# A change to a kernel

A Trainium2 kernel in raw Bass. Each change is traced through the code before it is run; then its result is given, and at the end why.

## The inputs

From the reference program:

~~~python
D_MODEL = 1024
BATCH = 1
SEQ = 256
DEPTH = 1
MEM_LEN = 256
HEAD_DIM = 64
LRU_WIDTH = D_MODEL // 2
LRU_BLOCKS = 8
LRU_BLOCK_W = LRU_WIDTH // LRU_BLOCKS
CONV_W = 4
LRU_C = 8.0
MOBA_HEADS = 4
MOBA_WIDTH = MOBA_HEADS * HEAD_DIM
MOBA_BLOCK = 256
MOBA_TOPK = 3
Q_CHUNK = 128
MEM_HEADS = 4
MEM_WIDTH = MEM_HEADS * HEAD_DIM
MIX_WIDTH = LRU_WIDTH + MOBA_WIDTH + MEM_WIDTH
IN_WIDTH = 2 * LRU_WIDTH + 3 * MOBA_WIDTH + MEM_WIDTH
D_FF = ((8 * D_MODEL // 3 + 127) // 128) * 128
NORM_EPS = 1e-6
DEPTH_2 = 2
CONV_DIM = 512
CONV_WIDTH = 3
NSA_HEADS = 8
NSA_GROUPS = 2
HEADS_PER_GROUP = NSA_HEADS // NSA_GROUPS
ROT_DIM = HEAD_DIM // 4
ROPE_THETA = 500000.0
CMP_BLOCK = 32
CMP_STRIDE = 16
CMP_HIDDEN = 256
SLC_BLOCK = 64
N_SELECT = 16
WINDOW = 512
MEM_HEAD_DIM = 128
D_FF_2 = 2816
Q_BLOCK = 128
EPS = 1e-6
NEG = -1e30
BIG = 1e30
MIX_IN = 3 * CONV_DIM + NSA_HEADS * HEAD_DIM + 6 * NSA_GROUPS * HEAD_DIM + 3 * NSA_HEADS + MEM_HEADS * MEM_HEAD_DIM + 3 * D_MODEL
def setup_inputs(seed=0):
    out = dict(first_inputs(seed))
    for name, value in second_inputs(seed + 1).items():
        if name != "x":
            out[name + "_2"] = value
    return out
def setup_inputs(seed=0):
    import zlib
    import numpy as np
    out = dict(_drawn_inputs(seed))
    spreads = {}
    factors = {'ffn1_norm': 3.093,
     'mix_norm': 3.153,
     'mem_norm': 8.0,
     'lru_a_b': 55.08,
     'lru_x_b': 46.236,
     'moba_q_norm': 8.0,
     'moba_k_norm': 8.0,
     'mem_q_norm': 8.0,
     'mem_k_norm': 8.0,
     'ffn2_norm': 10.843,
     'mem_norm_2': 39.869,
     'cmp_pos_k_2': 64.0,
     'cmp_k_b1_2': 200.0,
     'cmp_v_b1_2': 200.0,
     'lru_conv_b': 4.967,
     'ffn1_norm_pre_2': 38.467,
     'ffn1_norm_post_2': 55.275,
     'mix_norm_post_2': 30.786,
     'cmp_pos_v_2': 8.0,
     'cmp_k_w1_2': 8.0,
     'cmp_k_w2_2': 8.0,
     'cmp_v_w1_2': 8.0,
     'cmp_v_w2_2': 8.0,
     'w_branch_nsa_2': 6.361,
     'ffn2_norm_pre_2': 44.349,
     'ffn2_norm_post_2': 64.0,
     'conv_w_2': 4.635,
     'w_branch_conv_2': 4.719}
    for name, (base, spread) in spreads.items():
        noise = np.random.default_rng([zlib.crc32(name.encode()), seed]).standard_normal(out[name].shape)
        drawn = base * np.exp(spread * noise) if base else spread * noise
        out[name] = __import__('jax').numpy.asarray(drawn.astype(out[name].dtype))
    for name, factor in factors.items():
        out[name] = (out[name] * factor).astype(out[name].dtype)
    return out
~~~

## The kernel

This version passes the check below. Parts that the changes do not touch are left out, as marked.

~~~python
from contextlib import ExitStack
import numpy as np
import concourse.bass as bass
from concourse import mybir
F32 = mybir.dt.float32
F32R = mybir.dt.float32r
I32 = mybir.dt.int32
ALU = mybir.AluOpType
ACT = mybir.ActivationFunctionType
AX_X = mybir.AxisListType.X
P = 128
T = 256
TT = T // P
D = 1024
KD = D // P
# ... lines 16 to 22 left out
HD = 64
MEM_HD = 128
LRU_TILES = 4
# ... lines 26 to 28 left out
CMP_BLOCK, CMP_STRIDE = 32, 16
N_CMP = T // CMP_STRIDE - 1
CMP_HIDDEN = 256
CMP_PAIRS = CMP_BLOCK // 2
GROUPS = 2
NSA_HEADS = 8
GATES = 3 * NSA_HEADS
ROT = 8
ROPE_THETA = 500000.0
UNIT = 2048
# ... lines 39 to 44 left out
B1_LRU_X, B1_QK, B1_VC, B1_LRU_G, B1_OUT = B1_MEM + 2, B1_MEM + 4, B1_MEM + 6, B1_MEM + 8, B1_MEM + 10
# ... lines 46 to 50 left out
L_KV, L_Q, L_KVS, L_QMEM, L_STEPS = L_CONV + 6, L_CONV + 7, L_CONV + 9, L_CONV + 11, L_CONV + 13
L_MERGE = [L_STEPS + k for k in (0, 3, 6, 7)] + [L_STEPS + k for k in range(8, 16)]
L_CMP = (L_STEPS + 1, L_STEPS + 4)
# ... lines 54 to 61 left out
F1_LRU_G = (16, 17)
F1_HEADS = {"q": 12, "k": 13, "mem_k": 14, "mem_q": 15}
F_MEMK, F_MEMV, F_CONV, F_KV, F_GATE, F_Q, F_GATE_T, F_KVS, F_QMEM, F_PLAIN = 0, 2, 4, 10, 11, 12, 14, 15, (17, 20), 18
F_MERGE = [21, 24, 29, 32] + list(range(34, 42))
F_CMP, F_HID, F_ROT, F_KCVC, F_FILLS = (22, 27), (26, 31), (23, 25, 28, 30), 33, 42
assert F1_FILLS % 3 == 0 and F_FILLS % 3 == 0
# ... lines 68 to 86 stand in the diff
    at = 0
    for name, width in widths:
        table[name] = (at, width)
        at += width
    return at
B1P_N = columns(B1P, [("a_w", 512), ("x_w", 512), ("conv_w", 16), ("conv_b", 4), ("a_b", 4), ("x_b", 4),
                      ("lam", 4), ("g_mem", 8), ("g_heads", 4)])
LP_N = columns(LP, [("gate_w", KD * GATES), ("k_w2", 256), ("v_w2", 128), ("k_b1", 2), ("v_b1", 2),
                    ("pos_k", 16), ("pos_v", 16), ("conv_w", 12), ("g_mem", 8)])
CONST = {}
CONST_N = columns(CONST, [("ident", P), ("causal", 384), ("zero", 1), ("cmp_mask", TT * 16),
                          ("cmp_valid", TT), ("inv_freq", ROT)])
ALIBI_N = 4 * 384
class Section:
    def __init__(self, layer=None):
        self.layer = layer
    def at(self, first, per_layer, k):
        return k if self.layer is None else self.layer * per_layer + (first + k)
# ... lines 105 to 110 left out
    def fill(self, f):
        return self.at(F1_FILLS, F_FILLS, f)
def wait(eng, sem, value):
    if not isinstance(value, int) or value > 0:
        eng.wait_ge(sem, value)
class Steps:
    def __init__(self, eng, sem, first, per_layer):
        self.eng, self.sem, self.totals = eng, sem, (first, per_layer)
    def enter(self, sec):
        self.sec, self.n = sec, 0
# ... lines 121 to 131 left out
class Job:
    def __init__(self, q, k, v, bias, scale, keys, causal, m, row, tile, first, last, factor=None):
        self.q, self.k, self.v, self.bias, self.scale = q, k, v, bias, scale
        self.keys, self.causal, self.m, self.row = keys, causal, m, row
        self.tile, self.first, self.last, self.factor = tile, first, last, factor
        self.key_tiles = -(-keys // P)
        self.tile_done = last and (m == P or row > 0)
    def width(self, i):
        return min(self.keys, P * (i + 1)) if self.causal else self.keys
    def rows(self, kt):
        return min(P, self.keys - P * kt)
    def span(self, kt):
        return P * kt if self.causal else 0
    def blocks(self):
        return [(kt, i, T * kt + P * i - self.span(kt))
                for kt in range(self.key_tiles) for i in range(TT) if P * i >= self.span(kt)]
    def pt_width(self):
        return T * self.key_tiles - sum(self.span(kt) for kt in range(self.key_tiles))
def build(nc, stream, b1_params, l_params, pre_in, post_in, x_in, mem1_in, mem2_in, pos_in, const_in, alibi_in, out):
    with ExitStack() as ctx:
# ... lines 152 to 159 left out
        def new(name, shape, dtype=F32):
            return place(name, shape, room(4 * int(np.prod(shape[1:]))), dtype)
        raw = new("raw", [P, RING, UNIT])
        hi = new("hi", [P, RING, UNIT], F32R)
        lo = new("lo", [P, RING, UNIT], F32R)
        x = new("x", [P, TT, D])
        r_scaled = room(8192)
# ... lines 167 to 175 stand in the diff
        memkT = place("memkT", [P, 4, T], r_memk)
        lru_y = place("lru_y", [P, LRU_TILES, T], r_memk)
        memv = new("memv", [P, TT, 512])
        r_big = room(24576)
        mem_in = place("mem_in", [P, TT, D], r_big)
        memT_hi = place("memT_hi", [P, KD, T], r_big + 8192, F32R)
        memT_lo = place("memT_lo", [P, KD, T], r_big + 16384, F32R)
        lru_in = place("lru_in", [P, LRU_TILES, T + CONV_W - 1], r_big)
        lru_xb = place("lru_xb", [P, LRU_TILES, T], r_big + 4160)
        lru_r = place("lru_r", [P, LRU_TILES, T], r_big + 4160 + 4096)
        lru_i = place("lru_i", [P, LRU_TILES, T], r_big + 4160 + 2 * 4096)
        lru_m = place("lru_m", [P, LRU_TILES, T], r_big)
        lru_a = place("lru_a", [P, LRU_TILES, T], r_big + 4160 + 3 * 4096)
# ... lines 189 to 191 left out
        merge = place("merge", [P, 3 * KD * T], r_big)
# ... lines 193 to 209 left out
        qT = place("qT", [P, 4, T], r_qT)
# ... lines 211 to 214 left out
        headT = place("headT", [P, 8, T], r_headT)
# ... lines 216 to 219 left out
        v_sb = new("v_sb", [P, TT, 2, P])
        r_prob = room(4096)
        prob = place("prob", [P, 2, TT, T], r_prob)
# ... lines 223 to 228 left out
        probT = place("probT", [P, 2, 512], r_pT)
# ... lines 230 to 237 left out
        hid = [new(f"hid{c}", [P, 2, GROUPS * N_CMP]) for c in range(2)]
        kcT = new("kcT", [P, GROUPS * N_CMP])
        vc = new("vc", [P, GROUPS, HD])
        gates = new("gates", [P, TT, GATES])
# ... lines 242 to 251 left out
        lam_t = new("lam_t", [P, 7, LRU_TILES])
# ... lines 253 to 261 left out
        ident = cst("ident")
        causal = cst("causal")
        cmp_mask = cst("cmp_mask").rearrange("p (i n) -> p i n", i=TT)
        def psum(name):
            return ctx.enter_context(nc.psum_tensor(name, [P, 4, 512], F32))
        acc = psum("acc")
        work = psum("work")
        def sem(name):
            return ctx.enter_context(nc.semaphore(name))
        landed = [sem(f"landed{s}") for s in range(RING)]
        hi_ready, lo_ready, unit_used = sem("hi_ready"), sem("lo_ready"), sem("unit_used")
        ident_loaded, x_loaded, mem_loaded = sem("ident_loaded"), [sem(f"x_loaded{i}") for i in range(TT)], sem("mem_loaded")
        tables_loaded, half_set = sem("tables_loaded"), sem("half_set")
        sq_ready, pow_asked, pow_ready = sem("sq_ready"), sem("pow_asked"), sem("pow_ready")
        xs_ready, xT_ready = sem("xs_ready"), sem("xT_ready")
        xhi_ready, xlo_ready = sem("xhi_ready"), sem("xlo_ready")
        pre_loaded, post_loaded = sem("pre_loaded"), sem("post_loaded")
        silu_ready, h_ready = sem("silu_ready"), sem("h_ready")
        hThi_ready, hTlo_ready = sem("hThi_ready"), sem("hTlo_ready")
        sum0_ready, sum1_ready = sem("sum0_ready"), sem("sum1_ready")
        ysq_ready, x_ready = sem("ysq_ready"), sem("x_ready")
# ... lines 283 to 289 stand in the diff
                                                      sem("lam_ready"))
        xb_ready, lru_a_ready, m2_ready, mult_ready, lruy_ready, lruhi_ready = (
            sem("xb_ready"), sem("lru_a_ready"), sem("m2_ready"), sem("mult_ready"), sem("lruy_ready"),
            sem("lruhi_ready"))
        lrulo_ready, gelu_ready = sem("lrulo_ready"), sem("gelu_ready")
        gwhi_ready, gwlo_ready = sem("gwhi_ready"), sem("gwlo_ready")
        hi_piece = sem("hi_piece")
        conv_ready, convhi_ready, convlo_ready = sem("conv_ready"), sem("convhi_ready"), sem("convlo_ready")
        rot_ready, cmpx_ready, cmphi_ready, cmplo_ready = (sem("rot_ready"), sem("cmpx_ready"),
                                                           sem("cmphi_ready"), sem("cmplo_ready"))
        br_half, gate_ready = sem("br_half"), sem("gate_ready")
        br_read, merged_ready = sem("br_read"), sem("merged_ready")
        mhi_ready, mlo_ready = sem("mhi_ready"), sem("mlo_ready")
        stored = sem("stored")
# ... lines 304 to 311 stand in the diff
                    return headT[HD * (h % 2):HD * (h % 2) + HD, 2 * kind + h // 2, :]
                made = []
                for h in range(4):
                    made.append(Job(
                        q=lambda i, h=h: head(0, h)[:, P * i:P * i + P], k=lambda n, h=h: head(1, h)[:, 0:n],
                        v=lambda kt, h=h: v_sb[:, kt, h // 2, HD * (h % 2):HD * (h % 2) + HD],
                        bias=lambda i, n, h=h: alibi[:, h, P * i:P * i + n], scale=HD ** -0.5, keys=T,
                        causal=True, m=HD, row=HD * (h % 2), tile=h // 2, first=True, last=True))
                for h in range(4):
                    made.append(Job(
                        q=lambda i, h=h: head(2, h)[:, P * i:P * i + P], k=lambda n, h=h: head(3, h)[:, 0:n],
                        v=lambda kt, h=h: memv[:, kt, T + HD * h:T + HD * h + HD],
                        bias=lambda i, n: cst("zero").to_broadcast([P, n]), scale=HD ** -0.5, keys=T,
                        causal=False, m=HD, row=HD * (h % 2), tile=2 + h // 2, first=True, last=True))
                return made
            made = []
            for h in range(4):
                made.append(Job(
                    q=lambda i, h=h: qmemT[:, h, P * i:P * i + P], k=lambda n, h=h: memkT[:, h, 0:n],
# ... lines 331 to 357 stand in the diff
            b = 2 if t < 4 else 1
            return br_hi[b][:, t % 4, :], br_lo[b][:, t % 4, :]
# ... lines 360 to 383 left out
        def _(sp):
            def load(sec, n, at, trip=0, static=False):
                wait(sp, lo_ready, sec.unit(n - RING + 1) + trip * RING)
# ... lines 387 to 456 left out
        def _(act):
            def split_high(sec, n, trip=0):
                s = n % RING
                wait(act, unit_used, sec.unit(n - RING + 1) + trip * RING)
                act.wait_ge(landed[s], sec.landed(n) + trip * 16)
                nc.scalar.activation(hi[:, s, :], raw[:, s, :], ACT.Copy).then_inc(hi_ready, 1)
            def high_piece(sec, n, begin, end):
                s = n % RING
                if begin == 0:
                    act.wait_ge(unit_used, sec.unit(n - RING + 1))
                    act.wait_ge(landed[s], sec.landed(n))
                nc.scalar.activation(hi[:, s, begin:end], raw[:, s, begin:end], ACT.Copy).then_inc(hi_ready if end == UNIT else hi_piece, 1)
            def load_pre(sec, r):
                row = r if sec.layer is None else sec.layer * 3 + (3 + r)
# ... lines 471 to 485 left out
            def mem_high(sec, r, gain):
                act.wait_ge(xT_ready, sec.at(16, 16, 4 + r + 1))
                for c in range(2):
                    kt = 2 * r + c
                    ins = nc.scalar.activation(memT_hi[:, kt, :], work[:, 2 + r % 2, T * c:T * c + T], ACT.Copy,
                                               scale=gain[:, kt:kt + 1])
                ins.then_inc(xhi_ready, 1)
            def ffn(sec, u0, k, begin=None, mem_gain=None, more=True):
# ... lines 494 to 523 left out
                nc.scalar.activation(hT_last[0].rearrange("p f t -> p (f t)"), h_sb, ACT.Copy).then_inc(hThi_ready, 1)
# ... lines 525 to 542 left out
            def copy_out(bank, dst, func=ACT.Copy):
                nc.scalar.activation(dst, bank, func).then_inc(evac_done, 1)
            def pair(tile, w):
                return tile[:, 2 * w:2 * w + 2, :].rearrange("p c t -> p (c t)")
            def exps(sec, n, job):
                for i in range(TT):
                    act.wait_ge(scored, sec.at(2 * JOBS[0], 2 * JOBS[1], 2 * n + i + 1))
                    p = prob[:, n % 2, i, 0:job.width(i)]
                    nc.scalar.activation(p, p, ACT.Exp, bias=soft[:, n % 2, 0, i:i + 1], scale=-1.0,
# ... lines 552 to 562 stand in the diff
            load_pre(sec, 0)
            act.dma_start(const[:, P:CONST_N], const_in[:, P:CONST_N]).then_inc(tables_loaded, 16)
# ... lines 565 to 593 left out
            nc.scalar.activation(lam_t[:, 1, :], lam_t[:, 0, :], ACT.Exp).then_inc(lam_exp, 1)
            for w in range(2):
                bank = by_unit(sec, F1_LRU_X + w, B1_LRU_X + w)
                nc.scalar.activation(lru_in[:, 2 * w:2 * w + 2, CONV_W - 1:], bank.rearrange("p (c t) -> p c t", c=2),
                                     ACT.Copy).then_inc(evac_done, 1)
# ... lines 599 to 604 left out
            for i in range(TT):
                bank = by_unit(sec, F1_VC + i, B1_VC + 1)
                nc.scalar.activation(v_sb[:, i, :, :].rearrange("p s n -> p (s n)"), bank[:, 0:T], ACT.Copy)
                nc.scalar.activation(heads1[:, i, 8:12, :].rearrange("p h d -> p (h d)"), bank[:, T:2 * T],
                                     ACT.Copy).then_inc(evac_done, 1)
            for w in range(4):
                bank = by_small(sec, F1_GATE + w, S1_GATE + w)
                dst, bias = (lru_r, b1p("a_b")) if w < 2 else (lru_i, b1p("x_b"))
# ... lines 613 to 615 left out
                ins.then_inc(evac_done, 1)
            def head_out(name):
                kind = HEADS[name]
                nc.scalar.activation(pair(headT, kind), by_small(sec, F1_HEADS[name], S1_HEADS[name]), ACT.Copy,
                                     scale=b1p("g_heads")[:, kind:kind + 1]).then_inc(evac_done, 1)
            for name in ("q", "k", "mem_k"):
                head_out(name)
# ... lines 623 to 645 stand in the diff
            act.wait_ge(evac_done, F1_FILLS)
            nc.scalar.activation(lru_g, lru_g, ACT.Gelu_apprx_tanh).then_inc(gelu_ready, 1)
            split_high(sec, B1_OUT + 3)
            act.wait_ge(lruy_ready, 1)
            nc.scalar.activation(mix_hi[:, 0:LRU_TILES, :], lru_y, ACT.Copy).then_inc(lruhi_ready, 1)
            split_high(sec, B1_OUT + 4)
# ... lines 652 to 660 left out
            with act.Fori(0, LAYERS) as layer:
# ... lines 662 to 720 left out
                for c in range(2):
                    nc.scalar.activation(cmp_hi[c], cmp_x[c].rearrange("p m g n -> p m (g n)"), ACT.Copy).then_inc(cmphi_ready, 1)
# ... lines 723 to 731 left out
                def step_work(kind, k):
# ... lines 733 to 739 left out
                    elif kind == "hid":
# ... lines 741 to 744 left out
                        ins.then_inc(evac_done, 1)
                    elif kind == "rot":
                        copy_out(by_small(sec, F_ROT[k], S_ROT[k]), pair(headT, k))
                    else:
                        bank = by_small(sec, F_KCVC, S_KCVC)
                        nc.scalar.activation(kcT, bank[:, 0:GROUPS * N_CMP], ACT.Copy)
                        copy_out(bank[0:N_CMP, T:T + GROUPS * HD], vc[0:N_CMP, :, :].rearrange("p g d -> p (g d)"))
                def sigmoid(b):
                    g = merge[:, KD * T * b:KD * T * (b + 1)]
# ... lines 754 to 785 stand in the diff
                sigmoid(BRANCHES[2])
                for w in range(3, 6):
                    split_high(sec, L_BR + w + 2)
                for c in range(4):
                    act.wait_ge(merged_ready, layer * 4 + c + 1)
                    nc.scalar.activation(pair(merged_hi, c), pair(merged, c), ACT.Copy).then_inc(mhi_ready, 1)
# ... lines 792 to 803 left out
        def _(dve):
# ... lines 805 to 809 left out
            def low_piece(sec, n, begin, end, count):
                s = n % RING
                if end == UNIT:
                    dve.wait_ge(hi_ready, sec.unit(n + 1))
                else:
                    dve.wait_ge(hi_piece, sec.at(*PIECES, count))
                ins = nc.vector.tensor_tensor(lo[:, s, begin:end], raw[:, s, begin:end], hi[:, s, begin:end].bitcast(F32), ALU.subtract)
                if end == UNIT:
                    ins.then_inc(lo_ready, 1)
# ... lines 819 to 916 left out
            def score(sec, n, job):
                dve.wait_ge(qk_ready, sec.at(*JOBS, n + 1))
                nc.vector.memset(soft[:, n % 2, 2, :], 0.0)
# ... lines 920 to 926 stand in the diff
                dve.wait_ge(exp_ready, sec.at(2 * JOBS[0], 2 * JOBS[1], 2 * n + 2))
                step.link(nc.vector.reciprocal(soft[:, n % 2, 2, :], soft[:, n % 2, 1, :]))
                for i in range(TT):
                    p = prob[:, n % 2, i, 0:job.width(i)]
                    if job.factor is None:
                        ins = nc.vector.tensor_scalar(p, p, soft[:, n % 2, 2, i:i + 1], None, ALU.mult)
                    else:
                        ins = nc.vector.tensor_scalar(p, p, soft[:, n % 2, 2, i:i + 1], job.factor(i), ALU.mult, ALU.mult)
                    ins.then_inc(p_ready, 1)
            def low_tile(sec, job):
                if job.tile_done:
                    dve.wait_ge(tile_hi, sec.at(*TILES, job.tile + 1))
                    high, low = tile_dst(sec, job.tile)
                    nc.vector.tensor_tensor(low, tile_bank(job.tile), high.bitcast(F32), ALU.subtract).then_inc(tile_lo, 1)
# ... lines 941 to 949 left out
            def begin():
# ... lines 951 to 953 left out
                nc.vector.tensor_scalar(lam_t[:, 2, :], lam, -1.0, 0.0, ALU.mult, ALU.max).then_inc(lam_asked, 1)
                nc.vector.tensor_tensor(lam_t[:, 0, :], lam, lam_t[:, 6, :], ALU.min).then_inc(lam_asked, 1)
# ... lines 956 to 982 left out
            for half in range(2):
                split_low(sec, B1_LRU_X + half + 3)
                dve.wait_ge(evac_done, F1_LRU_X + half + 1)
# ... lines 986 to 1005 left out
            dve.wait_ge(evac_done, F1_QK + 2)
# ... lines 1007 to 1009 left out
            head_scaled(6, 0, 8)
            split_low(sec, B1_VC + 3)
# ... lines 1012 to 1030 stand in the diff
                    dve.wait_ge(lru_a_ready, c + 1)
                    step.link(nc.vector.tensor_tensor(lru_y[:, c, :], lru_a[:, c, :], lru_a[:, c, :], ALU.mult))
# ... lines 1033 to 1043 stand in the diff
            step.after(xi)
            step.link(nc.vector.tensor_tensor(lru_xb, lru_xb, lru_r, ALU.mult))
            for c in range(LRU_TILES):
                ins = nc.vector.tensor_tensor_scan(lru_m[:, c, :], lru_a[:, c, :], lru_xb[:, c, :], 0.0, ALU.mult, ALU.add)
            step.link(ins)
            dve.wait_ge(gelu_ready, 1)
            nc.vector.tensor_tensor(lru_y, lru_m, lru_g, ALU.mult).then_inc(lruy_ready, 1)
# ... lines 1051 to 1079 left out
            with dve.Fori(0, LAYERS) as layer:
# ... lines 1081 to 1136 left out
                dve.wait_ge(evac_done, sec.fill(F_GATE_T + 1))
# ... lines 1138 to 1156 left out
                def step_work(kind, k):
                    if kind == "merge":
                        split_low(sec, L_MERGE[k] + 2)
# ... lines 1160 to 1188 stand in the diff
                    dve.wait_ge(mhi_ready, layer * 4 + c + 1)
                    c2 = slice(2 * c, 2 * c + 2)
                    nc.vector.tensor_tensor(merged_lo[:, c2, :], merged[:, c2, :], merged_hi[:, c2, :].bitcast(F32),
                                            ALU.subtract).then_inc(mlo_ready, 1)
                for w in range(6):
# ... lines 1194 to 1200 stand in the diff
                    dve.wait_ge(gate_ready, layer * 3 + b + 1)
                    for k in range(2):
# ... lines 1203 to 1236 left out
        def _(pe):
# ... lines 1238 to 1253 left out
            def bank_free(sec, f, trip=0):
                wait(pe, evac_done, sec.fill(f - 2) + trip * 3)
# ... lines 1256 to 1262 left out
            def rows(sec, n, f, a=(xT_hi, xT_lo)):
                for half in range(2):
                    rows_unit(sec, n, f, half, a)
# ... lines 1266 to 1288 left out
            def channels(sec, n, f, trip=0, a=(xT_hi, xT_lo), begin=0, end=2 * KD):
                if begin == 0:
                    bank_free(sec, f, trip)
                    parts_ready(sec, n, trip)
                last = channel_steps(work[:, f % 3, :], n, a, begin, end)
                if end == 2 * KD:
                    last.then_inc(unit_used, 1)
# ... lines 1296 to 1378 left out
            def output(sec, n, a, ready, first=0):
# ... lines 1380 to 1385 left out
                for i in range(TT):
                    for c in range(2):
                        if i == 0 and c == 1:
                            parts_ready(sec, n + 3)
                        last = rows_half(n + 2 + c, 1 - first, i, acc[:, 2 * i + c, :], *a, first, ready if (c, i) == (0, 0) else None)
                        if (i, c) == (0, 1):
# ... lines 1392 to 1425 stand in the diff
            x_transposed(sec, 0)
            ffn(sec, B1_FFN1, 0, 0, mem=True)
# ... lines 1428 to 1445 left out
            def head_turn(name):
                kind = HEADS[name]
                transposes(sec, F1_HEADS[name], lambda c, i: heads1[:, i, 4 * kind + 2 * c:4 * kind + 2 * c + 2, :].rearrange("p h d -> p (h d)"))
            pe.wait_ge(heads_ready, 2)
            for name in ("q", "k", "mem_k"):
# ... lines 1451 to 1471 stand in the diff
                elif kt == KD - 1:
                    pe.wait_ge(tile_lo, jobs[-1].tile + 1)
                elif kt == 0:
                    pe.wait_ge(lrulo_ready, 1)
            output(sec, B1_OUT, (mix_hi, mix_lo), mixed_ready, first=1)
            x_transposed(sec, 3)
            ffn(sec, B1_FFN2, 1, F1_FILLS)
            with pe.Fori(0, LAYERS) as layer:
# ... lines 1480 to 1501 left out
                pe.wait_ge(evac_done, sec.fill(F_GATE + 1))
# ... lines 1503 to 1530 left out
                def compressed_out():
                    k_w2, v_w2 = (lp(name).rearrange("p (t d) -> p t d", t=2) for name in ("k_w2", "v_w2"))
                    pe.wait_ge(evac_done, sec.fill(F_HID[1] + 1))
# ... lines 1534 to 1543 left out
                def step_work(kind, k):
                    if kind == "merge":
                        channels(sec, L_MERGE[k], F_MERGE[k])
                    elif kind == "cmp":
                        compressed(k)
                    elif kind == "hid":
                        hidden(k)
                    elif kind == "rot":
                        pe.wait_ge(rot_ready, layer + 1)
                        if k == 1:
                            bank_free(sec, F_HID[0])
                        transposes(sec, F_ROT[k], lambda c, i: rot[:, i, 4 * k + 2 * c:4 * k + 2 * c + 2, :].rearrange("p h d -> p (h d)"))
                    else:
                        compressed_out()
                assert F_HID[0] - 2 > F_CMP[0] and F_ROT[3] + 1 >= F_HID[1] - 2 > F_CMP[1]
                operands = {0: F_QMEM[1] + 1, FIRST_NSA: F_ROT[3] + 1, FIRST_NSA + 2: F_KCVC + 1}
# ... lines 1560 to 1579 stand in the diff
                        pe.wait_ge(br_read, layer * 12 + (2 * w - 2))
                    parts_ready(sec, n)
# ... lines 1582 to 1587 left out
                            last.then_inc(br_half, 1)
                    last.then_inc(unit_used, 1)
# ... lines 1590 to 1596 stand in the diff
                pe.wait_ge(tile_lo, sec.at(*TILES, TILES[1]))
                branch(4)
# ... lines 1599 to 1629 left out
def ffn_units(w_in, w_out):
# ... lines 1631 to 1636 left out
    order = list(into[0])
# ... lines 1638 to 1640 left out
def output_units(w, first=0):
# ... lines 1642 to 1647 left out
    for name, value in fields.items():
        at, n = table[name]
# ... lines 1650 to 1656 left out
        at = 64 * (n % 2)
        t[at:at + 64, n // 2, at:at + 64] = w[n]
    return t
def constants():
    q = np.arange(P)
    made = np.zeros((P, CONST_N), np.float32)
    def put(name, value):
        at, n = CONST[name]
# ... lines 1665 to 1734 left out
~~~

## The check

Each version is built for the chip and then run in the instruction-level simulator with its race detector on. The run must end, and the outputs must be finite and agree with the reference within bounds. A version can fail by a data race, a semaphore race, a deadlock, NaN or inf, wrong values, a read of memory that it has not written, or a refusal by the build. The simulator fills memory that was never written with NaN and refuses most reads of bytes that still belong to an earlier tile.

## Change 1, to the kernel above

~~~diff
--- before.py
+++ after.py
@@ -68,19 +68,19 @@
 S1_GATE, S1_SMALL = 0, 8
 S1_HEADS = {"q": 4, "k": 5, "mem_k": 6, "mem_q": 7}
 S_GATE, S_GATE_T, S_PLAIN, S_ROT, S_HID, S_KCVC, S_SMALL = 0, 1, 2, (4, 5, 7, 8), (6, 9), 10, 11
-STEP_WORK = {0: (("cmp", 0),),
-             1: (("rot", 0), ("merge", 1), ("rot", 1), ("hid", 0)),
-             2: (("cmp", 1), ("rot", 2), ("merge", 2), ("rot", 3)),
-             3: (("hid", 1), ("merge", 3)),
-             4: (("kcvc", 0),)}
+STEP_WORK = {0: (("cmp", 0), ("rot", 0), ("merge", 1), ("rot", 1), ("hid", 0)),
+             1: (("cmp", 1), ("rot", 2), ("merge", 2), ("rot", 3), ("hid", 1), ("merge", 3)),
+             2: (("kcvc", 0),)}
 HEADS = {"q": 0, "k": 1, "mem_q": 2, "mem_k": 3}
-FIRST_NSA = 4
-CONV_STEP = 6
+FIRST_NSA = 2
+CONV_STEP = 3
 CONV_FREE = 8
-def merge_part(n):
-    h, b = divmod(n - FIRST_NSA, 3)
-    cuts = (0, 6, 11, 2 * KD)
-    return (4 + h, cuts[b], cuts[b + 1]) if n >= FIRST_NSA else None
+def merge_parts(p):
+    if p < FIRST_NSA:
+        return ()
+    t, b = divmod(p - FIRST_NSA, 3)
+    first = 4 + 2 * t
+    return (((first, 0, 11),), ((first, 11, 2 * KD), (first + 1, 0, 6)), ((first + 1, 6, 2 * KD),))[b]
 BRANCHES = (0, 2, 1)
 B1P, LP = {}, {}
 def columns(table, widths):
@@ -167,9 +167,9 @@
         xs = place("xs", [P, TT, D], r_scaled)
         heads1 = place("heads1", [P, TT, 16, HD], r_scaled)
         rot = place("rot", [P, TT, 16, HD], r_scaled)
+        params = new("params", [P, max(B1P_N, LP_N)])
         xT_hi = new("xT_hi", [P, KD, T], F32R)
         xT_lo = new("xT_lo", [P, KD, T], F32R)
-        params = new("params", [P, max(B1P_N, LP_N)])
         pre = new("pre", [P, D])
         post = new("post", [P, D])
         r_memk = room(4096)
@@ -283,7 +283,7 @@
         small_ready, evac_done = sem("small_ready"), sem("evac_done")
         qk_ready, scored, exp_ready, p_ready = sem("qk_ready"), sem("scored"), sem("exp_ready"), sem("p_ready")
         pT_ready, pT_copied = sem("pT_ready"), sem("pT_copied")
-        tile_ready, tile_hi, tile_lo = sem("tile_ready"), sem("tile_hi"), sem("tile_lo")
+        values_done, tile_hi, tile_lo = sem("values_done"), sem("tile_hi"), sem("tile_lo")
         trig_asked, trig_ready = sem("trig_asked"), sem("trig_ready")
         dve_step, pool_step = sem("dve_step"), sem("pool_step")
         heads_ready, lam_asked, lam_exp, lam_ready = (sem("heads_ready"), sem("lam_asked"), sem("lam_exp"),
@@ -304,8 +304,9 @@
         block = ctx.enter_context(nc.Block())
         POWS = (10, 13)
         JOBS = (8, 28)
+        PAIRS = (4, 14)
         TILES = (4, 8)
-        PIECES = (6, 2 * NSA_HEADS)
+        PIECES = (2, NSA_HEADS)
         def jobs_of(sec):
             if sec.layer is None:
                 def head(kind, h):
@@ -331,27 +332,34 @@
                     v=lambda kt, h=h: memv[:, kt, MEM_HD * h:MEM_HD * h + MEM_HD],
                     bias=lambda i, n: cst("zero").to_broadcast([P, n]), scale=MEM_HD ** -0.5, keys=T, causal=False,
                     m=MEM_HD, row=0, tile=h, first=True, last=True))
-            for h in range(NSA_HEADS):
+            def nsa(h, s):
                 g, pair, row = h // (NSA_HEADS // GROUPS), h // 2, HD * (h % 2)
                 rows = slice(row, row + HD)
                 common = dict(scale=HD ** -0.5, m=HD, row=row, tile=4 + pair)
-                for s in range(2):
-                    made.append(Job(
-                        q=lambda i, rows=rows, pair=pair: headT[rows, pair, P * i:P * i + P],
-                        k=lambda n, rows=rows, g=g, s=s: headT[rows, 4 + 2 * s + g, 0:n],
-                        v=lambda kt, g=g, s=s: v_sb[:, kt, s, HD * g:HD * g + HD],
+                if s < 2:
+                    return Job(
+                        q=lambda i: headT[rows, pair, P * i:P * i + P],
+                        k=lambda n: headT[rows, 4 + 2 * s + g, 0:n],
+                        v=lambda kt: v_sb[:, kt, s, HD * g:HD * g + HD],
                         bias=lambda i, n: causal[:, P * i:P * i + n], keys=T, causal=True,
                         first=s == 0, last=False,
-                        factor=lambda i, h=h, s=s: gates[:, i, 3 * h + 1 + s:3 * h + 2 + s], **common))
-                made.append(Job(
-                    q=lambda i, rows=rows, pair=pair: qT[rows, pair, P * i:P * i + P],
-                    k=lambda n, rows=rows, g=g: kcT[rows, N_CMP * g:N_CMP * g + n],
-                    v=lambda kt, g=g: vc[0:N_CMP, g, :], bias=lambda i, n: cmp_mask[:, i, 0:n], keys=N_CMP,
+                        factor=lambda i: gates[:, i, 3 * h + 1 + s:3 * h + 2 + s], **common)
+                return Job(
+                    q=lambda i: qT[rows, pair, P * i:P * i + P],
+                    k=lambda n: kcT[rows, N_CMP * g:N_CMP * g + n],
+                    v=lambda kt: vc[0:N_CMP, g, :], bias=lambda i, n: cmp_mask[:, i, 0:n], keys=N_CMP,
                     causal=False, first=False, last=True,
-                    factor=lambda i, h=h: gates[:, i, 3 * h:3 * h + 1], **common))
+                    factor=lambda i: gates[:, i, 3 * h:3 * h + 1], **common)
+            for t in range(NSA_HEADS // 2):
+                for s in range(3):
+                    made += [nsa(2 * t, s), nsa(2 * t + 1, s)]
             return made
+        def pair_of(p):
+            return (2 * p, 2 * p + 1)
+        def score_bank(n):
+            return work[:, 3, :] if n % 4 == 3 else acc[:, n % 4, :]
         def tile_bank(t):
-            return (acc, work)[t % 2][:, 3, 0:T]
+            return acc[:, 3, T * (t % 2):T * (t % 2) + T]
         def tile_dst(sec, t):
             if sec.layer is None:
                 return mix_hi[:, 4 + t, :], mix_lo[:, 4 + t, :]
@@ -552,11 +560,12 @@
                                          accum_out=soft[:, n % 2, 1, i:i + 1]).then_inc(exp_ready, 1)
             def copy_pT(sec, n, job):
                 act.wait_ge(pT_ready, sec.at(*JOBS, n + 1))
+                wait(act, values_done, sec.at(*PAIRS, n // 2))
                 r, w = job.rows(0), job.pt_width()
-                nc.scalar.activation(probT[0:r, n % 2, 0:w], acc[0:r, 2, 0:w], ACT.Copy).then_inc(pT_copied, 1)
-            def high_tile(sec, job):
+                nc.scalar.activation(probT[0:r, n % 2, 0:w], score_bank(n)[0:r, 0:w], ACT.Copy).then_inc(pT_copied, 1)
+            def high_tile(sec, n, job):
                 if job.tile_done:
-                    act.wait_ge(tile_ready, sec.at(*TILES, job.tile + 1))
+                    act.wait_ge(values_done, sec.at(*PAIRS, n // 2 + 1))
                     nc.scalar.activation(tile_dst(sec, job.tile)[0], tile_bank(job.tile), ACT.Copy).then_inc(tile_hi, 1)
             sec = Section()
             act.dma_start(ident, const_in[:, 0:P]).then_inc(ident_loaded, 16)
@@ -623,23 +632,26 @@
             act.wait_ge(lam_ready, 1)
             act.wait_ge(evac_done, F1_GATE + 2)
             jobs = jobs_of(sec)
-            exps(sec, 0, jobs[0])
-            for n, job in enumerate(jobs):
-                if n + 1 < len(jobs):
-                    exps(sec, n + 1, jobs[n + 1])
-                if n == 0:
+            for p in range(len(jobs) // 2):
+                for n in pair_of(p):
+                    exps(sec, n, jobs[n])
+                if p == 0:
                     head_out("mem_q")
-                if n < LRU_TILES:
-                    nc.scalar.activation(lru_a[:, n, :], lru_r[:, n, :], ACT.Exp, scale=lam_t[:, 5, n:n + 1])
-                    nc.scalar.activation(lru_m[:, n, :], lru_r[:, n, :], ACT.Tanh, scale=lam_t[:, 6, n:n + 1]).then_inc(lru_a_ready, 1)
-                g, q = divmod(n, 4)
-                if q == 3:
+                if p < LRU_TILES // 2:
+                    for c in (2 * p, 2 * p + 1):
+                        nc.scalar.activation(lru_a[:, c, :], lru_r[:, c, :], ACT.Exp, scale=lam_t[:, 5, c:c + 1])
+                        nc.scalar.activation(lru_m[:, c, :], lru_r[:, c, :], ACT.Tanh, scale=lam_t[:, 6, c:c + 1]).then_inc(lru_a_ready, 1)
+                g, q = divmod(p, 2)
+                if q == 1:
                     copy_out(by_unit(sec, F1_LRU_G[g], B1_LRU_G + g), pair(lru_g, g))
-                copy_pT(sec, n, job)
-                high_piece(sec, B1_OUT + g, UNIT // 4 * q, UNIT // 4 * (q + 1))
-                if n:
-                    high_tile(sec, jobs[n - 1])
-            high_tile(sec, jobs[-1])
+                for n in pair_of(p):
+                    copy_pT(sec, n, jobs[n])
+                high_piece(sec, B1_OUT + g, UNIT // 2 * q, UNIT // 2 * (q + 1))
+                if p:
+                    for n in pair_of(p - 1):
+                        high_tile(sec, n, jobs[n])
+            for n in pair_of(p):
+                high_tile(sec, n, jobs[n])
             split_high(sec, B1_OUT + 2)
             act.wait_ge(m2_ready, 1)
             nc.scalar.activation(lru_r, lru_m, ACT.Sqrt).then_inc(mult_ready, 1)
@@ -754,32 +766,31 @@
                     nc.scalar.activation(g, g, ACT.Sigmoid).then_inc(gate_ready, 1)
                 jobs = jobs_of(sec)
                 step_work("merge", 0)
-                exps(sec, 0, jobs[0])
-                for n, job in enumerate(jobs):
-                    if n + 1 < len(jobs):
-                        exps(sec, n + 1, jobs[n + 1])
-                    for kind, k in STEP_WORK.get(n, ()):
+                for p in range(len(jobs) // 2):
+                    for n in pair_of(p):
+                        exps(sec, n, jobs[n])
+                    for kind, k in STEP_WORK.get(p, ()):
                         step_work(kind, k)
-                    if merge_part(n):
-                        w, begin, end = merge_part(n)
+                        if (p, kind, k) == (0, "hid", 0):
+                            split_high(sec, L_CMP[1] + 2)
+                    for w, begin, end in merge_parts(p):
                         if end == 2 * KD:
                             if w == CONV_FREE:
                                 act.wait_ge(convlo_ready, layer + 1)
                             merge_out(w)
-                    if n == CONV_STEP:
+                        high_piece(sec, L_MERGE[w] + 2, P * begin, P * end)
+                    if p == CONV_STEP:
                         nc.scalar.activation(br_hi[0], conv_y, ACT.Copy).then_inc(convhi_ready, 1)
-                    copy_pT(sec, n, job)
-                    if merge_part(n):
-                        w, begin, end = merge_part(n)
-                        high_piece(sec, L_MERGE[w] + 2, P * begin, P * end)
-                    if n:
-                        high_tile(sec, jobs[n - 1])
-                    if n == 1:
-                        split_high(sec, L_CMP[1] + 2)
+                    for n in pair_of(p):
+                        copy_pT(sec, n, jobs[n])
+                    if p:
+                        for n in pair_of(p - 1):
+                            high_tile(sec, n, jobs[n])
                 act.wait_ge(evac_done, sec.fill(F_FILLS))
                 sigmoid(BRANCHES[0])
                 split_high(sec, L_BR + 2)
-                high_tile(sec, jobs[-1])
+                for n in pair_of(p):
+                    high_tile(sec, n, jobs[n])
                 split_high(sec, L_BR + 3)
                 sigmoid(BRANCHES[1])
                 split_high(sec, L_BR + 4)
@@ -920,7 +931,7 @@
                 for i in range(TT):
                     w = job.width(i)
                     nc.vector.tensor_tensor_reduce(
-                        out=prob[:, n % 2, i, 0:w], in0=acc[:, n % 2, T * i:T * i + w], in1=job.bias(i, w),
+                        out=prob[:, n % 2, i, 0:w], in0=score_bank(n)[:, T * i:T * i + w], in1=job.bias(i, w),
                         scale=-job.scale, scalar=BIG, op0=ALU.add, op1=ALU.min,
                         accum_out=soft[:, n % 2, 0, i:i + 1]).then_inc(scored, 1)
             def normalise(sec, n, job):
@@ -1012,19 +1023,17 @@
             dve.wait_ge(evac_done, F1_VC + 2)
             head_roots(8, 4)
             head_scaled(7, 8, 4)
-            def out_low(n):
-                u, q = divmod(n, 4)
-                low_piece(sec, B1_OUT + u, UNIT // 4 * q, UNIT // 4 * (q + 1), 3 * u + q + 1)
+            def out_low(p):
+                u, q = divmod(p, 2)
+                low_piece(sec, B1_OUT + u, UNIT // 2 * q, UNIT // 2 * (q + 1), u + 1)
             jobs = jobs_of(sec)
             dve.wait_ge(tables_loaded, 48)
-            score(sec, 0, jobs[0])
-            normalise(sec, 0, jobs[0])
-            for n, job in enumerate(jobs):
-                if n + 1 < len(jobs):
-                    score(sec, n + 1, jobs[n + 1])
-                    normalise(sec, n + 1, jobs[n + 1])
-                if 1 <= n <= LRU_TILES:
-                    c = n - 1
+            for p in range(len(jobs) // 2):
+                for n in pair_of(p):
+                    score(sec, n, jobs[n])
+                for n in pair_of(p):
+                    normalise(sec, n, jobs[n])
+                for c in (2 * p, 2 * p + 1) if p < LRU_TILES // 2 else ():
                     if c == 0:
                         dve.wait_ge(evac_done, F1_GATE + 4)
                     xi = step.mark(nc.vector.tensor_tensor(lru_xb[:, c, :], lru_xb[:, c, :], lru_i[:, c, :], ALU.mult))
@@ -1033,11 +1042,14 @@
                     ins = nc.vector.scalar_tensor_tensor(lru_m[:, c, :], lru_y[:, c, :], 1.0, lru_m[:, c, :], ALU.add, ALU.mult)
                     if c == LRU_TILES - 1:
                         ins.then_inc(m2_ready, 1)
-                if n:
-                    out_low(n - 1)
-                    low_tile(sec, jobs[n - 1])
-            out_low(len(jobs) - 1)
-            low_tile(sec, jobs[-1])
+                if p > 1:
+                    for n in pair_of(p - 2):
+                        low_tile(sec, jobs[n])
+                if p:
+                    out_low(p - 1)
+            out_low(p)
+            for n in pair_of(p - 1) + pair_of(p):
+                low_tile(sec, jobs[n])
             split_low(sec, B1_OUT + 2)
             dve.wait_ge(mult_ready, 1)
             step.link(nc.vector.memset(lru_r[:, :, 0:1], 1.0))
@@ -1160,29 +1172,27 @@
                     elif kind == "cmp":
                         for half in range(2):
                             split_low(sec, L_CMP[k] + half + 2)
-                def merge_low(n):
-                    w, begin, end = merge_part(n)
-                    h, b = divmod(n - FIRST_NSA, 3)
-                    low_piece(sec, L_MERGE[w] + 2, P * begin, P * end, 2 * h + b + 1)
+                def merge_low(p):
+                    for w, begin, end in merge_parts(p):
+                        low_piece(sec, L_MERGE[w] + 2, P * begin, P * end, w - 4 + 1)
                 jobs = jobs_of(sec)
                 step_work("merge", 0)
-                score(sec, 0, jobs[0])
-                normalise(sec, 0, jobs[0])
-                for n, job in enumerate(jobs):
-                    if n + 1 < len(jobs):
-                        score(sec, n + 1, jobs[n + 1])
-                    for kind, k in STEP_WORK.get(n, ()):
+                for p in range(len(jobs) // 2):
+                    for n in pair_of(p):
+                        score(sec, n, jobs[n])
+                    for n in pair_of(p):
+                        normalise(sec, n, jobs[n])
+                    if p > 1:
+                        for n in pair_of(p - 2):
+                            low_tile(sec, jobs[n])
+                    for kind, k in STEP_WORK.get(p, ()):
                         step_work(kind, k)
-                    if merge_part(n - 1):
-                        merge_low(n - 1)
-                    if n == CONV_STEP + 1:
+                    merge_low(p)
+                    if p == CONV_STEP + 1:
                         dve.wait_ge(convhi_ready, layer + 1)
                         nc.vector.tensor_tensor(br_lo[0], conv_y, br_hi[0].bitcast(F32), ALU.subtract).then_inc(convlo_ready, 1)
-                    if n + 1 < len(jobs):
-                        normalise(sec, n + 1, jobs[n + 1])
-                    if n:
-                        low_tile(sec, jobs[n - 1])
-                merge_low(len(jobs) - 1)
+                for n in pair_of(p - 1):
+                    low_tile(sec, jobs[n])
                 partial = []
                 gate = merge.rearrange("p (b c t) -> p b c t", b=3, c=KD)
                 def merged_low(c):
@@ -1194,7 +1204,8 @@
                     split_low(sec, L_BR + w + 2)
                     b, half = w // 2, w % 2
                     if w == 1:
-                        low_tile(sec, jobs[-1])
+                        for n in pair_of(p):
+                            low_tile(sec, jobs[n])
                     if w == 5:
                         merged_low(0)
                         merged_low(1)
@@ -1392,34 +1403,41 @@
                             last.then_inc(sum0_ready, 1)
                         elif i == 1:
                             last.then_inc(unit_used, 1)
-            def scores(sec, n, job):
-                if n >= 2:
-                    pe.wait_ge(scored, sec.at(2 * JOBS[0], 2 * JOBS[1], 2 * n - 2))
-                for i in range(TT):
-                    w = job.width(i)
-                    last = nc.tensor.matmul(acc[:, n % 2, T * i:T * i + w], job.q(i), job.k(w), start=True, stop=True)
-                last.then_inc(qk_ready, 1)
-            def turn(sec, n, job):
-                pe.wait_ge(p_ready, sec.at(2 * JOBS[0], 2 * JOBS[1], 2 * n + 2))
-                if n >= 1:
-                    pe.wait_ge(pT_copied, sec.at(*JOBS, n))
-                for kt, i, at in job.blocks():
-                    r = job.rows(kt)
-                    last = nc.tensor.transpose(acc[0:r, 2, at:at + P], prob[:, n % 2, i, P * kt:P * kt + r], ident)
-                last.then_inc(pT_ready, 1)
-            def values(sec, n, job):
-                pe.wait_ge(pT_copied, sec.at(*JOBS, n + 1))
-                if job.first and job.tile >= 2:
-                    pe.wait_ge(tile_lo, sec.at(*TILES, job.tile - 1))
-                at = 0
-                for kt in range(job.key_tiles):
-                    r, span = job.rows(kt), job.span(kt)
-                    y = tile_bank(job.tile)[job.row:job.row + job.m, span:T]
-                    last = nc.tensor.matmul(y, job.v(kt), probT[0:r, n % 2, at:at + T - span],
-                                            start=job.first and kt == 0, stop=job.last and kt == job.key_tiles - 1)
-                    at += T - span
-                if job.tile_done:
-                    last.then_inc(tile_ready, 1)
+            def scores(sec, p, jobs):
+                a, b = pair_of(p)
+                if p >= 2:
+                    pe.wait_ge(pT_copied, sec.at(*JOBS, b - 3))
+                for i in range(TT):
+                    for n in (a, b):
+                        job = jobs[n]
+                        w = job.width(i)
+                        last = nc.tensor.matmul(score_bank(n)[:, T * i:T * i + w], job.q(i), job.k(w), start=True, stop=True)
+                        if i == TT - 1:
+                            last.then_inc(qk_ready, 1)
+            def turn(sec, p, jobs):
+                for n in pair_of(p):
+                    job = jobs[n]
+                    pe.wait_ge(p_ready, sec.at(2 * JOBS[0], 2 * JOBS[1], 2 * n + 2))
+                    for kt, i, at in job.blocks():
+                        r = job.rows(kt)
+                        last = nc.tensor.transpose(score_bank(n)[0:r, at:at + P], prob[:, n % 2, i, P * kt:P * kt + r], ident)
+                    last.then_inc(pT_ready, 1)
+            def value(job, n, kt):
+                r, span = job.rows(kt), job.span(kt)
+                at = sum(T - job.span(k) for k in range(kt))
+                y = tile_bank(job.tile)[job.row:job.row + job.m, span:T]
+                return nc.tensor.matmul(y, job.v(kt), probT[0:r, n % 2, at:at + T - span],
+                                        start=job.first and kt == 0, stop=job.last and kt == job.key_tiles - 1)
+            def values(sec, p, jobs):
+                a, b = pair_of(p)
+                pe.wait_ge(pT_copied, sec.at(*JOBS, b + 1))
+                if jobs[a].first and jobs[a].tile:
+                    pe.wait_ge(tile_lo, sec.at(*TILES, jobs[a].tile))
+                tiles = range(jobs[a].key_tiles)
+                order = [(n, kt) for n in (a, b) for kt in tiles] if jobs[a].m == P else [(n, kt) for kt in tiles for n in (a, b)]
+                for n, kt in order:
+                    last = value(jobs[n], n, kt)
+                last.then_inc(values_done, 1)
             sec = Section()
             pe.sem_inc(unit_used, 1)
             pe.wait_ge(ident_loaded, 16)
@@ -1451,21 +1469,21 @@
                 head_turn(name)
             jobs = jobs_of(sec)
             pe.wait_ge(evac_done, F1_HEADS["k"] + 1)
-            scores(sec, 0, jobs[0])
-            for n, job in enumerate(jobs):
-                if n + 1 < len(jobs):
-                    if n + 1 == 4:
-                        pe.wait_ge(evac_done, F1_HEADS["mem_q"] + 1)
-                    scores(sec, n + 1, jobs[n + 1])
-                if n == 0:
+            scores(sec, 0, jobs)
+            for p in range(len(jobs) // 2):
+                if p == 0:
                     pe.wait_ge(heads_ready, 3)
                     head_turn("mem_q")
-                g, q = divmod(n, 4)
-                channels(sec, B1_LRU_G + g, F1_LRU_G[g], begin=4 * q, end=4 * q + 4)
-                turn(sec, n, job)
-                if n:
-                    values(sec, n - 1, jobs[n - 1])
-            values(sec, len(jobs) - 1, jobs[-1])
+                g, q = divmod(p, 2)
+                channels(sec, B1_LRU_G + g, F1_LRU_G[g], begin=8 * q, end=8 * q + 8)
+                turn(sec, p, jobs)
+                if p:
+                    values(sec, p - 1, jobs)
+                if p + 1 < len(jobs) // 2:
+                    if p + 1 == 2:
+                        pe.wait_ge(evac_done, F1_HEADS["mem_q"] + 1)
+                    scores(sec, p + 1, jobs)
+            values(sec, p, jobs)
             def mixed_ready(kt):
                 if kt == LRU_TILES:
                     pe.wait_ge(tile_lo, jobs[-1].tile)
@@ -1560,20 +1578,19 @@
                 jobs = jobs_of(sec)
                 step_work("merge", 0)
                 pe.wait_ge(evac_done, sec.fill(operands[0]))
-                scores(sec, 0, jobs[0])
-                for n, job in enumerate(jobs):
-                    if n + 1 < len(jobs):
-                        if n + 1 in operands:
-                            pe.wait_ge(evac_done, sec.fill(operands[n + 1]))
-                        scores(sec, n + 1, jobs[n + 1])
-                    for kind, k in STEP_WORK.get(n, ()):
+                scores(sec, 0, jobs)
+                for p in range(len(jobs) // 2):
+                    for kind, k in STEP_WORK.get(p, ()):
                         step_work(kind, k)
-                    if merge_part(n):
-                        w, begin, end = merge_part(n)
+                    for w, begin, end in merge_parts(p):
                         channels(sec, L_MERGE[w], F_MERGE[w], begin=begin, end=end)
-                    turn(sec, n, job)
-                    if n:
-                        values(sec, n - 1, jobs[n - 1])
+                    turn(sec, p, jobs)
+                    if p:
+                        values(sec, p - 1, jobs)
+                    if p + 1 < len(jobs) // 2:
+                        if p + 1 in operands:
+                            pe.wait_ge(evac_done, sec.fill(operands[p + 1]))
+                        scores(sec, p + 1, jobs)
                 def branch(w):
                     b, n = BRANCHES[w // 2], L_BR + w
                     if w >= 2:
@@ -1590,7 +1607,7 @@
                 pe.wait_ge(convlo_ready, layer + 1)
                 pe.wait_ge(evac_done, sec.fill(F_FILLS))
                 branch(0)
-                values(sec, len(jobs) - 1, jobs[-1])
+                values(sec, p, jobs)
                 branch(1)
                 branch(2)
                 branch(3)
~~~

### Trace

1. Hunks, in order.
   - STEP_WORK is folded from five trips into three. FIRST_NSA goes 4→2, CONV_STEP 6→3, and `merge_part` becomes `merge_parts`.
   - `params` is allocated before `xT_hi`/`xT_lo`.
   - `tile_ready` becomes `values_done`.
   - PAIRS (4, 14) is added and PIECES becomes (2, 8).
   - Jobs are reordered into pairs. `score_bank` uses acc 0..2 and work 3, and `tile_bank` uses both halves of acc bank 3.
   - ACT: `copy_pT`, `high_tile` and both job loops go by pairs.
   - DVE: `score` reads `score_bank`, and the loops score a pair and then normalise it. `low_tile` lags by two pairs.
   - PE: `scores`, `turn` and `values` go by pairs. `scores(p + 1)` moves from before the step work to after `turn(p)` and `values(p - 1)`.

2. Allocation. `params` only changes place, so total size does not change. xT tiles take 8·256·4 = 8192 bytes each. Nothing grows.

3. Counts.
   - Section one has 8 jobs, so 4 pairs. The layer has 4 + 24 = 28 jobs, so 14 pairs. PAIRS agrees.
   - Non-final pieces: section one has one per unit for two units, which is 2. In the layer, w = 4..11 gives 8. `w - 4 + 1` and `u + 1` match these.
   - Merge parts: p=2 gives (4,0,11); p=3 gives (4,11,16),(5,0,6); p=4 gives (5,6,16); p=13 gives (11,6,16). Every w from 4 to 11 is covered once, and P·16 = 2048 = UNIT.

4. Score banks. Could `scores(p)` overwrite a live bank? Pair p shares its banks with pair p-2. `pe.wait_ge(pT_copied, sec.at(*JOBS, b - 3))` with b = 2p+1 asks for 2p-2 copies, so jobs 0..2p-3, which is through pair p-2. `turn` writes its own score bank after `p_ready` 2n+2, and that follows DVE's read. Transposed widths: causal 128+128+128 = 384, which fits 512. Compressed keys give 256. Closed by the `pT_copied` wait.

5. `prob` and `soft` slots n % 2. DVE `score` of pair p overwrites the slots of pair p-1. It waits `qk_ready`, which comes from matmuls issued after `turn(p - 1)`. The Trainium skill's TensorE page states that MATMULs complete in program order, so those transposes have finished reading. `probT`: ACT waits `values_done` at pair count n//2 before it copies. Closed.

6. Tile bank acc 3. Does a new tile's PE write meet a read of the other half? `values` waits `tile_lo` ≥ `jobs[a].tile` when the pair is first, so every earlier tile has been read by ACT and then DVE. Within a 64-row pair the groups sit in rows 0..63 and 64..127, which are different quadrants, so `start` in one leaves the other's bits. With m = 128, job a finishes all kt before job b starts in the other columns, and clearing bits leaves a's data. Closed.

7. Deadlock at p=6 in the layer. PE `values(5)` needs tile 4 low. DVE runs `low_tile` of pair 4 at p=6 after `normalise(6)`. That needs ACT `exps(6)`, which follows ACT's p=5 `high_tile` of pair 4. PE has already issued `scores(6)` at the end of p=5. No cycle. Last trip: ACT `copy_pT` of pair 13 needs `values_done` 13, given by `values(12)` in the loop; `values(13)` then runs after `branch(0)`. No cycle.

8. Units at p=0. PE uses STEPS+1, +2 (cmp 0), then +3 (merge 1). ACT splits STEPS+6 after hid 0, when unit +3 has been issued on PE without needing that split. DVE low splits 3, 4, 5 occur at p=0 and 6, 7, 8, 9 at p=1. Order is kept.

9. Operands. Pair 2 needs the rotated heads: the `operands[2]` wait is `F_ROT[3] + 1` = 31 fills, made before `scores(2)`. Pair 4 needs `F_KCVC + 1` = 34 fills before `scores(4)`. Both come before their readers.

10. What else did those waits cover? The unchanged line reads `assert F_HID[0] - 2 > F_CMP[0] and F_ROT[3] + 1 >= F_HID[1] - 2 > F_CMP[1]`. Numbers: 24 > 22 and 31 ≥ 29 > 27. `bank_free(f)` waits `sec.fill(f - 2)`, so fill 31 (hid 1) needs 29 evacuations, meaning fills 0..28. Fill 28 is rot 2, and both use bank 28 % 3 = 31 % 3 = 1 of `work`. The assert compares this need with the `F_ROT[3] + 1` operand wait, so that wait stands in for hid 1's bank wait. For hid 0 the stand-in is `if k == 1: bank_free(sec, F_HID[0])` inside rot 1, which would be redundant if `hidden` waited on its own.

11. Before the change: at n=3 PE ran `if n + 1 in operands` with key FIRST_NSA = 4, waiting 31 evacuations. It then ran `scores(4)`, and then STEP_WORK[3] with hid 1. Fill 28 was therefore out before fill 31.

12. After the change, PE trip p=1 runs STEP_WORK[1]: cmp 1 (27), rot 2 (28), merge 2 (29), rot 3 (30), hid 1 (31), merge 3 (32), then `turn(1)` and `values(0)`, and only then `if p + 1 in operands` with key 2. The 31-evacuation wait now follows hid 1.

13. Does an earlier wait order it anyway? `channels` for merge 2 does `bank_free(29)`, which is 27. Transposes for rot 3 need at most their own bank, `bank_free(30)`, which is 28, so fills 0..27. That covers cmp 1's output, hid 1's operand, but not fill 28. Merge 2's unit STEPS+6 was split high by ACT at p=0, and its low part comes from DVE, whose `split_low` does not depend on ACT's copy of rot 2. So nothing printed orders ACT's `copy_out(by_small(..., S_ROT[2]), pair(headT, 2))`, a read of `work` bank 1, before hid 1's matmul into that bank.

14. The body of `hidden` is left out. A private wait there would close this, but the rot 1 line and the assert both argue against one. By the skill's PSUM page, a TensorE write and a ScalarE read on one bank and quadrant at once are a collision, and the hardware does not stall them.

15. Remaining places. merge 3 (fill 32) goes through `channels` with its own `bank_free`. The convolution split at ACT p=3 follows `exps(3)`, so it follows `values(1)`, and DVE's low part at p=4 waits `convhi_ready`. The `branch` banks are left out, so the clash of `branch(1)` with tile 7 in acc 3 cannot be judged.

16. Weighing: pair counts, score banks, tile halves and cycles close. The displaced wait of steps 10 to 13 is met in the first layer trip. Its timing may be kind because merge 2 lies between, but a detector that follows ordering should report the unordered PE write against the ACT read. The forecast is a data race on `work` bank 1 between rot 2's evacuation and hid 1, with doubt left only by the unseen body of `hidden`.

Verdict before the run: it fails with a data race (chance of passing: 22 in 100).

### Result

The version failed with a data race.

~~~text
PsumBankConflict: PSUM bank conflict (core 0): PE WRITE(work) and the earlier Activation READ(work) both use PSUM bank 5, partitions 0-31, and nothing orders them: the earlier instruction is Activation instruction #405 and engine PE is only synchronized with Activation instructions through #404.
Prior Instruction I-1337 : ACT Activation wait:S[small_ready]>=R[Activation_tmp_1334] out=[dt.float32@headT_100_set+1024:[[2048, 128], [1, 512]]] in=[dt.float32@work_set+512:[[2048, 128], [1, 512]], 0, 1, 0] func=ActivationFunctionType.Copy  update:S[evac_done]++1
Current Instruction I-7247 :  PE Matmult out=[dt.float32@work_set+512:[[2048, 128], [1, 30]]] in=[dt.float32@const_117_set:[[555, 30], [1, 30]], dt.float32@cmp_rows1_121_set:[[256, 30], [1, 128]]] start_tensor_calc=True stop_tensor_calc=True is_transpose=True tile_size=(32, 128) tile_position=(0, 0) 
~~~

## Trying a fix

Steps 10 to 13 found it. PSUM bank 5 is `work` bank 1; Activation #405, writing `headT` +1024, is rot 2's evacuation, and the PE transpose of `cmp_rows1` is hid 1. A repair must supply 29 evacuations before `hidden(1)`; the wait belongs directly there.

~~~diff
--- before.py
+++ after.py
@@ -1566,4 +1566,5 @@
                         compressed(k)
                     elif kind == "hid":
+                        bank_free(sec, F_HID[k])
                         hidden(k)
                     elif kind == "rot":
~~~

For hid 1 the added wait asks for fills 0 to 28, so rot 2's read of `work` bank 1 is ordered first. ACT reaches that evacuation without needing hid 1, so no cycle arises; hid 0's wait is already met. `compressed_out` waits for hid 1 itself. The remaining doubt is a second fault, chiefly the unseen banks of `branch(1)` against tile 7 in `acc` bank 3. Chance of passing: 77 in 100.

The patched version passed the check.

The run confirms that PE's wait for 29 fills ahead of `hidden(1)` removes the conflict and makes no deadlock; the patched version was not run on a chip. The patch cures the fault and keeps every part of the change. For hid 0 the same line repeats a count that rot 1 already waited for. Rot 3's branch, just ahead of hid 1, could hold the wait instead. That hid 1 is the transpose of `cmp_rows1` was guessed from a left-out body.

## Why change 1 failed

A write into a `work` bank by fill f needs `evac_done` at `sec.fill(f - 2)`, the rule printed in `bank_free`. Before the change the operand wait, keyed `FIRST_NSA: F_ROT[3] + 1`, supplied more than that ahead of hid 1. The PSUM page of the Trainium skill says that a TensorE write and a ScalarE read on one bank and quadrant collide, with no stall and mostly wrong read data. A chip is exposed whenever they overlap (not run).

The trace in hindsight. Steps 10 to 13 decided it, and they hold. Step 13's count for rot 3 and step 14's view of `hidden` rested on left-out bodies; the result settles that no wait there covered fill 28. Step 15 left open whether `branch(1)` clashes with tile 7 in `acc` bank 3. The patched version keeps that order and passed, so the simulator raises no objection there.

To carry over. When a change moves work across a wait on another engine's counter, check which reuse of a buffer or PSUM bank that wait also covered, and recount the earlier waits against the last use of that memory. An assert that compares the two counts does not see the order of the waits.
